# A change to a kernel

A Trainium2 kernel in Tile for eight cores. Each change is traced through the code before it is run; then its result is given, and at the end why.

## The inputs

From the reference program:

~~~python
D_MODEL = 1024
BATCH = 1
SEQ = 512
DEPTH = 1
CHUNK = 64
N_MIXERS = 2
N_GDN_LAYERS = (DEPTH + N_MIXERS - 1) // N_MIXERS
N_SB_LAYERS = DEPTH // N_MIXERS
GDN_HEAD_DIM = 128
GDN_QK_HEADS = D_MODEL // GDN_HEAD_DIM
GDN_V_HEADS = 2 * GDN_QK_HEADS
GDN_KEY_DIM = GDN_QK_HEADS * GDN_HEAD_DIM
GDN_VAL_DIM = GDN_V_HEADS * GDN_HEAD_DIM
GDN_CONV_DIM = 2 * GDN_KEY_DIM + GDN_VAL_DIM
GDN_IN_DIM = GDN_CONV_DIM + GDN_VAL_DIM + 2 * GDN_V_HEADS
CONV_WIDTH = 4
SB_HEAD_DIM = 64
SB_HEADS = D_MODEL // SB_HEAD_DIM
Q_BLOCK = 128
FFN_HIDDEN = -(-(8 * D_MODEL) // (3 * 256)) * 256
EPS = 1e-6
kernel_name = "hybrid_gdn_stickbreaking_trunk"
_drawn_inputs = setup_float32
def setup_float32(seed: int = 0) -> dict:
    key = jax.random.key(0)
    ks = jax.random.split(key, 20)
    nrm = jax.random.normal
    f32 = jnp.float32
    x = nrm(ks[0], (BATCH, SEQ, D_MODEL), f32)
    gdn_w_in = nrm(ks[1], (N_GDN_LAYERS, D_MODEL, GDN_IN_DIM), f32) * D_MODEL ** -0.5
    gdn_conv_w = nrm(ks[2], (N_GDN_LAYERS, GDN_CONV_DIM, CONV_WIDTH), f32) * CONV_WIDTH ** -0.5
    gdn_a_log = jnp.log(jax.random.uniform(ks[3], (N_GDN_LAYERS, GDN_V_HEADS), f32, 1.0, 16.0))
    dt = jnp.exp(jax.random.uniform(ks[4], (N_GDN_LAYERS, GDN_V_HEADS), f32,
                                    math.log(1e-3), math.log(1e-1)))
    gdn_dt_bias = dt + jnp.log(-jnp.expm1(-dt))
    gdn_norm_w = 1.0 + 0.02 * nrm(ks[5], (N_GDN_LAYERS, GDN_HEAD_DIM), f32)
    gdn_w_out = nrm(ks[6], (N_GDN_LAYERS, GDN_VAL_DIM, D_MODEL), f32) * GDN_VAL_DIM ** -0.5
    sb_w_qkv = nrm(ks[7], (N_SB_LAYERS, D_MODEL, 3 * D_MODEL), f32) * D_MODEL ** -0.5
    sb_w_o = nrm(ks[8], (N_SB_LAYERS, D_MODEL, D_MODEL), f32) * D_MODEL ** -0.5
    mix_norm_w = 1.0 + 0.02 * nrm(ks[9], (DEPTH, D_MODEL), f32)
    ffn_norm_w = 1.0 + 0.02 * nrm(ks[10], (DEPTH, D_MODEL), f32)
    ffn_w_gate = nrm(ks[11], (DEPTH, D_MODEL, FFN_HIDDEN), f32) * D_MODEL ** -0.5
    ffn_w_up = nrm(ks[12], (DEPTH, D_MODEL, FFN_HIDDEN), f32) * D_MODEL ** -0.5
    ffn_w_down = nrm(ks[13], (DEPTH, FFN_HIDDEN, D_MODEL), f32) * FFN_HIDDEN ** -0.5
    final_norm_w = 1.0 + 0.02 * nrm(ks[14], (D_MODEL,), f32)
    return {"x": x, "gdn_w_in": gdn_w_in, "gdn_conv_w": gdn_conv_w, "gdn_a_log": gdn_a_log,
            "gdn_dt_bias": gdn_dt_bias, "gdn_norm_w": gdn_norm_w, "gdn_w_out": gdn_w_out,
            "sb_w_qkv": sb_w_qkv, "sb_w_o": sb_w_o, "mix_norm_w": mix_norm_w,
            "ffn_norm_w": ffn_norm_w, "ffn_w_gate": ffn_w_gate, "ffn_w_up": ffn_w_up,
            "ffn_w_down": ffn_w_down, "final_norm_w": final_norm_w}
def setup_float32(seed=0):
    import zlib
    import numpy as np
    out = dict(_drawn_inputs(seed))
    spreads = {}
    factors = {'gdn_norm_w': 4.45, 'mix_norm_w': 2.993, 'ffn_norm_w': 4.415, 'final_norm_w': 2.871}
    for name, (base, spread) in spreads.items():
        noise = np.random.default_rng([zlib.crc32(name.encode()), seed]).standard_normal(out[name].shape)
        drawn = base * np.exp(spread * noise) if base else spread * noise
        out[name] = __import__('jax').numpy.asarray(drawn.astype(out[name].dtype))
    for name, factor in factors.items():
        out[name] = (out[name] * factor).astype(out[name].dtype)
    return out
def setup_inputs():
    return {k: jnp.asarray(v).astype(jnp.bfloat16) for k, v in setup_float32(0).items()}
~~~

## The kernel

This version passes the check below. Parts that the changes do not touch are left out, as marked.

~~~python
import contextlib
from concourse import mybir, masks
import concourse.bass as bass
from concourse.kernels.custom_comms import mesh
from concourse.kernels.custom_comms.operand import DstId, remote_transfer
from concourse.libnrt import PhysicalAddress, get_dma_mask_from_physical, logical_to_physical_core_id
AF = mybir.ActivationFunctionType
ALU = mybir.AluOpType
BF = mybir.dt.bfloat16
F32 = mybir.dt.float32
G8 = [list(range(8))]
EPS = 1e-6
def input_shard_spec():
    return {
        "ffn_w_gate": (None, None, "hbm"),
        "ffn_w_up": (None, None, "hbm"),
        "ffn_w_down": (None, "hbm", None),
    }
def bc(ap, axis, n):
    a = ap.unsqueeze(axis)
    shp = list(a.shape)
    shp[axis] = n
    return a.broadcast_to(shp)
def phys(arm, rank):
    return logical_to_physical_core_id(arm.logical - arm.logical % 8 + rank, arm.node_id_4 & 1, trn_type="TRN2")
def send(cc, arm, rank, pieces):
    to = phys(arm, rank)
    mask = get_dma_mask_from_physical(arm.pa.phys, to)
    pa = PhysicalAddress.from_phys(to)
    for src, dst, sem in pieces:
        cc.remote_dma_fused([remote_transfer(dst_ids=[DstId(rid=pa.rid, pnc=pa.pnc)], dma_engine_mask=mask, remote_sem=sem.sem, src=src, dst=dst)])
def incs_at(arm, rank, senders):
    return sum(get_dma_mask_from_physical(phys(arm, r), phys(arm, rank)).bit_count() for r in senders)
def kernel(tc, ins, outs):
    nc = tc.nc
    V, S, P, T = nc.vector, nc.scalar, nc.gpsimd, nc.tensor
    x = ins["x"][0]
    w_in = ins["gdn_w_in"][0].rearrange("(k p) n -> p k n", p=128)
    with tc.sbuf_pool(name="sb", bufs=1) as sb, tc.psum_pool(name="ps", bufs=8) as pp:
        def tl(shape, dt, name, tag=None):
            if tag:
                return sb.tile(shape, dt, name=name, tag=tag)
            return sb.tile(shape, dt, name=name)
        def bank(name, dt=F32, shape=None, tag="t"):
            return pp.tile(shape or [128, 512], dt, name=name, tag=tag, bufs={"t": 4, "f": 3, "s": 1}[tag])
# ... lines 46 to 83 left out
        G = [(0, 4), (4, 8), (8, 11)]
# ... lines 85 to 90 left out
        def loadd(i, n, tag):
            t = tl([128, n, 1024], BF, f"wd{i}", tag)
            for j in range(n):
                wd[i + j] = t[:, j]
                nc.sync.dma_start(t[:, j], wdr[:, i + j, :])
        HS = [slice(0, 64), slice(64, 128)]
        E = mybir.EngineType
        v42 = lambda t: t.rearrange("p (n h) -> p n h", h=2)
        idb = tl([128, 128], BF, "idb")
# ... lines 100 to 110 left out
        nw = tl([128, 28], F32, "nw")
# ... lines 112 to 120 left out
        def mkdg(eng, g):
            eng.tensor_tensor(dg[:, g], bc(idb[:], 1, 4), bc(cw[:, g, :], 2, 128), ALU.mult)
        def proj(gi, w, tag="f"):
            p = bank("pproj", tag=tag)
            for k in range(8):
                T.matmul(p[:], w[:, k, :], hT[:, k, :], start=(k == 0), stop=(k == 7))
            V.tensor_tensor(pj[:, gi, 3:515], p[:], rb[:], ALU.mult)
        def dummy(n):
            for _ in range(n):
                T.matmul(pwarm[:], warm[:, 0:128], warm[:], start=True, stop=True)
        b16 = tl([128, 128], BF, "b16")
        b32 = tl([128, 128], BF, "b32")
        def blockdiag(b, n):
            nb_ = 128 // n
            P.memset(b[:], 1.0)
            v = b[:].rearrange("p (a f) -> p a f", f=n)
            P.affine_select(out=v, in_=v, compare_op=ALU.is_ge, fill=0.0, base=0, pattern=[[-n, nb_], [0, n]], channel_multiplier=1)
            P.affine_select(out=v, in_=v, compare_op=ALU.is_ge, fill=0.0, base=n - 1, pattern=[[n, nb_], [0, n]], channel_multiplier=-1)
        with tc.manual_schedule(engines={E.PE, E.Activation, E.DVE, E.Pool}):
# ... lines 140 to 144 left out
            V.memset(pj[:, :, 0:3], 0.0)
            masks.make_identity(nc, idb[:])
            P.memset(mhalf[:], -0.5)
            P.memset(Ub[:], 1.0)
# ... lines 149 to 154 left out
            dummy(6)
            pnw = bank("pnw", BF, [128, 28], "f")
            pt = {}
            for hf in range(2):
                for kk in range(2):
                    pt[hf, kk] = bank(f"pt{hf}{kk}", BF, [128, 4, 256])
            def xtr(n):
                for k in range(8):
                    T.transpose(pt[n // 2, k // 4][:, k % 4, (n % 2) * 128 : (n % 2) * 128 + 128], xt[n][:, k * 128 : (k + 1) * 128], idb[:])
            def xsq(n):
                junk = sb.tile([128, 1024], BF, name="junk", bufs=1)
                S.activation(junk[:], xt[n][:], AF.Square, scale=1.0 / 32, accum_out=ssx[:, n : n + 1])
            def xr(a, b):
                P.tensor_scalar(ssx[:, a:b], ssx[:, a:b], EPS, None, ALU.add)
                P.tensor_tensor(rx[:, a:b], ssx[:, a:b], mhalf[:, a:b], ALU.pow)
            def xev(eng, hf, k):
                cs = slice(hf * 256, hf * 256 + 256)
                src = pt[hf, k // 4][:, k % 4, :]
                if eng is S:
                    S.activation(hT[:, k, cs], src, AF.Copy, scale=nw[:, 20 + k : 21 + k])
                else:
                    V.tensor_scalar(hT[:, k, cs], src, nw[:, 20 + k : 21 + k], None, ALU.mult)
            xtr(0)
            T.transpose(pnw[:, 20:28], mxn[:], idb[0:8, 0:8])
            junk0 = tl([128, 1024], BF, "junk0", "QT")
            V.scalar_tensor_tensor(junk0[:], xt[0][:], 1.0 / 1024, xt[0][:], ALU.mult, ALU.mult, accum_out=ssx[:, 0:1])
            V.tensor_copy(nw[:, 20:28], pnw[:, 20:28])
            xtr(1)
            P.tensor_tensor(Lb[:], BDb[:], Ub[:], ALU.subtract)
            P.memset(mi[:], 0.0)
            P.memset(ms[:], 0.0)
            for hs in HS:
                P.affine_select(out=ms[hs], in_=ms[hs], compare_op=ALU.is_gt, fill=-30000.0, base=0, pattern=[[-1, 64]], channel_multiplier=1)
            for k in range(8):
# ... lines 189 to 192 left out
            xsq(2)
            for hs in HS:
                P.affine_select(out=mi[hs], in_=mi[hs], compare_op=ALU.is_ge, fill=-30000.0, base=0, pattern=[[1, 64]], channel_multiplier=-1)
            blockdiag(b16, 16)
# ... lines 197 to 201 left out
            xr(3, 4)
            for hs in HS:
                P.tensor_copy(L64[hs], Lb[hs, hs])
            for k in range(4, 8):
# ... lines 206 to 208 left out
            V.tensor_tensor(rxl[:], rx[:], rxh[:], ALU.subtract)
            for hs in HS:
                P.tensor_copy(U64[hs], Ub[hs, hs])
            P.memset(halfb[:], 0.0)
# ... lines 213 to 219 left out
            P.memset(mplus[:], 0.5)
            for hs in HS:
                P.tensor_copy(m16[hs], b16[hs, hs])
                P.tensor_copy(id64[hs], idb[hs, hs])
                P.tensor_tensor(m32[hs], b32[hs, hs], b16[hs, hs], ALU.subtract)
                P.tensor_tensor(m64[hs], ones[hs, hs], b32[hs, hs], ALU.subtract)
# ... lines 226 to 228 left out
            def kproj(hf, ks):
                cs = slice(hf * 256, hf * 256 + 256)
                for k in ks:
                    T.matmul(pk_[:, cs], wk[:, k, :], hT[:, k, cs], start=(k == 0), stop=(k == 7))
            def baproj(hf):
                for n in (2 * hf, 2 * hf + 1):
                    for k in range(8):
                        T.matmul(pba[:, n, :], hT[:, k, n * 128 : (n + 1) * 128], wba[:, k, :], start=(k == 0), stop=(k == 7))
            def rbmm(ns):
                for n in ns:
                    T.matmul(prb[:, n * 128 : (n + 1) * 128], rxh[:, n : n + 1].broadcast_to([128, 128]), idb[:], start=True, stop=False)
                    T.matmul(prb[:, n * 128 : (n + 1) * 128], rxl[:, n : n + 1].broadcast_to([128, 128]), idb[:], start=False, stop=True)
            kproj(0, range(8))
            baproj(0)
# ... lines 243 to 246 left out
            pEi = bank("pEi", F32, [128, 8, 64])
            T.matmul(pEs[:], idb[:], bc(ms[:], 1, 8), start=True, stop=False)
            T.matmul(pEi[:], idb[:], bc(mi[:], 1, 8), start=True, stop=False)
            u = tl([128, 2, 4, 2], F32, "u")
            V.tensor_tensor(u[:, 0], pba[:, :, 2:4], bc(rx[:], 2, 2), ALU.mult)
            V.scalar_tensor_tensor(u[:, 1], pba[:, :, 0:2], -1.0, bc(rx[:], 2, 2), ALU.mult, ALU.mult)
            V.tensor_tensor(u[:, 0], u[:, 0], bc(dt_b[:], 1, 4), ALU.add)
            uf = u[:].rearrange("p a n h -> p (a n h)")
            ua = tl([128, 16], F32, "ua")
            V.scalar_tensor_tensor(ua[:], uf, -1.0, uf, ALU.mult, ALU.max)
            for hf in range(2):
                cs = slice(hf * 256, hf * 256 + 256)
                S.activation(rb[:, cs], prb[:, cs], AF.Copy)
                V.tensor_tensor(pj[:, 1, 3 + hf * 256 : 259 + hf * 256], pk_[:, cs], rb[:, cs], ALU.mult)
            eA = tl([128, 2], F32, "eA")
# ... lines 262 to 265 left out
            sp = tl([128, 16], F32, "sp")
            V.scalar_tensor_tensor(sp[:], uf, 0.0, ua[:], ALU.max, ALU.add)
            g = tl([128, 8], F32, "g")
            gb = tl([128, 8], BF, "gb")
            gl = tl([128, 8], BF, "gl")
            lb = tl([128, 2, 8], BF, "lb")
            V.scalar_tensor_tensor(v42(gb[:]), v42(sp[:, 0:8]), -1.0, bc(eA[:], 1, 4), ALU.mult, ALU.mult)
            gL = tl([128, 8, 64], BF, "gL", "BT")
            gU = tl([128, 8, 64], BF, "gU", "W2")
            st = tl([128, 7, 8], F32, "st")
# ... lines 276 to 285 left out
            pck = bank("pck")
            kth = tl([128, 512], F32, "kth", "W1")
            kT = tl([128, 512], BF, "kT", "kT")
            sqk = tl([128, 512], BF, "sqk")
            c0, c1 = slice(0, 256), slice(256, 512)
            bv = [bank("pv0"), None]
            def vproj(h, ks):
                for k in ks:
                    T.matmul(bv[h][:], wv[:, k, 128 * h : 128 * h + 128], hT[:, k, :], start=(k == 0), stop=(k == 7))
# ... lines 295 to 299 left out
            for i in range(2):
                T.matmul(pEs[:], idb[:], bc(lb[:, i], 2, 64), start=False, stop=False)
            vproj(0, range(2, 3))
            T.matmul(pEs[:], Ub[:], gL[:], start=False, stop=True)
            vproj(0, range(3, 4))
            ex = tl([128, 7, 8], F32, "ex")
# ... lines 306 to 313 left out
            S.activation(Es[:], pEs[:], AF.Exp)
            V.scalar_tensor_tensor(kT[:, c0], kth[:, c0], 1.0, pck[:, c0], ALU.add, ALU.mult)
            V.scalar_tensor_tensor(kT[:, c1], kth[:, c1], 1.0, pck[:, c1], ALU.add, ALU.mult)
            V.tensor_tensor(sqk[:, c0], kT[:, c0], kT[:, c0], ALU.mult)
            S.activation(sqk[:, c1], kT[:, c1], AF.Square)
            for n in range(4):
                for c in range(2):
                    ks = kT[:, n * 128 + c * 64 : n * 128 + c * 64 + 64]
                    T.matmul(pKK[HS[c], n, :], ks, ks, start=True, stop=True)
            vproj(0, range(4, 5))
            for n in range(4):
                T.matmul(psk[:, n : n + 1], sqk[:, n * 128 : (n + 1) * 128], ones[:, 0:1], start=True, stop=True)
            for i, lh in enumerate((Ub[:], BDb[:], halfb[:, 0, :], halfb[:, 1, :])):
                T.matmul(pst[:, 8 * i : 8 * i + 8], lh, gb[:], start=True, stop=False)
                T.matmul(pst[:, 8 * i : 8 * i + 8], lh, gl[:], start=False, stop=True)
            T.matmul(pEi[:], Lb[:], gU[:], start=False, stop=True)
            pkr = bank("pkr", BF, [128, 4, 128])
            for n in range(4):
                T.transpose(pkr[:, n, :], kT[:, n * 128 : (n + 1) * 128], idb[:])
            vproj(0, range(5, 8))
            bv[1] = None
            Esv = Es[:].rearrange("p (n h) j -> p n h j", h=2)
            V.tensor_scalar(rk2[:], psk[:], -1.0, -4 * EPS, ALU.mult, ALU.add)
            V.reciprocal(rk2[:], rk2[:])
            def mkN(i):
                for n in (2 * i, 2 * i + 1):
                    V.scalar_tensor_tensor(Ns[i][:, 2 * (n % 2) : 2 * (n % 2) + 2, :], bc(pKK[:, n, :], 1, 2), rk2[:, n : n + 1], Esv[:, n], ALU.mult, ALU.mult)
            mkN(0)
            V.tensor_copy(st[:, 0:4, :].rearrange("p a b -> p (a b)"), pst[:, 0:32])
            V.tensor_tensor(st[:, 6], st[:, 0], st[:, 5], ALU.add)
            V.tensor_tensor(st[:, 4], st[:, 1], st[:, 0], ALU.subtract)
            mkN(1)
# ... lines 346 to 348 left out
            nbg = tl([128, 8], BF, "nbg")
            S.activation(kr[:], pkr[:], AF.Copy)
            S.activation(Ei[:].rearrange("p n h j -> p (n h) j"), pEi[:], AF.Exp)
            S.activation(ex[:].rearrange("p a b -> p (a b)"), st[:].rearrange("p a b -> p (a b)"), AF.Exp)
            S.preload_act_table_set("silu_and_others")
            P.tensor_scalar(rk[:], rk2[:], -1.0, None, ALU.mult)
            P.tensor_tensor(rk[:], rk[:], mplus[:], ALU.pow)
            kbn = tl([128, 8, 128], BF, "kbn", "kbn")
            dE = tl([128, 8, 64], BF, "dE")
            def mm(out, lhsT, rhs, start=True, stop=True):
                for m in range(4):
                    for c in range(2):
                        T.matmul(out[HS[c], m, :], lhsT[HS[c], m, :], rhs[HS[c], m, :], start=start, stop=(start or m == 3))
            def pb(name, dt=F32):
                return bank(name, dt, [128, 4, 64])
            D = [dict(N=Ns[i]) for i in range(2)]
            kd = tl([128, 8, 128], BF, "kd", "kd")
            def tstep(name, f, eng, add=None):
                def run():
                    ps_ = []
# ... lines 369 to 372 left out
                    for i in range(2):
                        t = tl([128, 4, 64], BF, f"{name}_{i}")
                        if add == "I":
                            V.tensor_tensor(t[:], ps_[i][:], bc(id64[:], 1, 4), ALU.add)
                        elif add:
                            V.tensor_tensor(t[:], ps_[i][:], D[i][add][:], ALU.add)
                        elif eng[i] == "S":
                            S.activation(t[:], ps_[i][:], AF.Copy)
                        else:
                            V.tensor_copy(t[:], ps_[i][:])
                        D[i][name] = t
                return run
            def first():
                ps_ = []
                for i in range(2):
# ... lines 388 to 390 left out
                    for m in range(4):
                        for c in range(2):
                            T.transpose(pNT[HS[c], m, :], Ns[i][HS[c], m, :], idb[HS[c], HS[c]])
                    for nm in ("N16", "T1", "N16T", "NT", "B32T", "B64T"):
                        d[nm] = tl([128, 4, 64], BF, f"{nm}_{i}")
# ... lines 396 to 399 left out
                V.tensor_copy(exb[:].rearrange("p a b -> p (a b)"), ex[:].rearrange("p a b -> p (a b)"))
                V.tensor_tensor(v42(nbg[:]), v42(ex[:, 6]), bc(rk2[:], 2, 2), ALU.mult)
                P.tensor_tensor(kbn[:].rearrange("p (n h) d -> p n h d", h=2), bc(kr[:], 2, 2), bc(v42(nbg[:]), 3, 128), ALU.mult)
                P.tensor_tensor(dE[:], bc(id64[:], 1, 8), bc(exb[:, 0], 2, 64), ALU.mult)
                for i in range(2):
                    S.activation(D[i]["NT"][:], ps_[i][:], AF.Copy)
                for i in range(2):
                    d = D[i]
                    V.tensor_tensor(d["T1"][:], d["N16"][:], bc(id64[:], 1, 4), ALU.add)
                for i in range(2):
                    P.tensor_tensor(D[i]["B32T"][:], D[i]["NT"][:], bc(m32[:], 1, 4), ALU.mult)
            def pool3():
                for i in range(2):
                    P.tensor_tensor(D[i]["B64T"][:], D[i]["NT"][:], bc(m64[:], 1, 4), ALU.mult)
            def e_q():
                V.tensor_tensor(pj[:, 0, 3:515], bq[0][:], rb[:], ALU.mult)
            bq = []
            def u_q(ks):
                def f():
                    if not bq:
                        bq.append(bank("pq", tag="f"))
                    for k in ks:
                        T.matmul(bq[0][:], wq[:, k, :], hT[:, k, :], start=(k == 0), stop=(k == 7))
                return f
            def e_kd(m):
                S.activation(kd[:, m, :], kr[:, m // 2, :], AF.Copy, scale=ex[:, 4, m : m + 1])
            W1 = tl([128, 8, 128], BF, "W1", "W1")
            W2 = tl([128, 8, 64], BF, "W2", "W2")
            GT = tl([128, 8, 128], BF, "GT", "GT")
            BT = tl([128, 8, 64], BF, "BT", "BT")
            def mmw(p, lhsT, rhs, i, start=True):
                for m in range(4):
                    for c in range(2):
                        T.matmul(p[HS[c], m, :], lhsT[HS[c], m, :], rhs[HS[c], 4 * i + m, :], start=start, stop=(start or m == 3))
            def w1(i):
                p = bank("pW1", F32, [128, 4, 128])
                mmw(p, D[i]["T5"], kd, i)
                S.activation(W1[:, 4 * i : 4 * i + 2, :], p[:, 0:2], AF.Copy)
                V.tensor_copy(W1[:, 4 * i + 2 : 4 * i + 4, :], p[:, 2:4])
            def w2(i):
                p = pb("pW2")
                mmw(p, D[i]["T5"], ATf, i)
                S.activation(W2[:, 4 * i : 4 * i + 4, :], p[:], AF.Copy)
            def gt(i):
                p = bank("pGT", F32, [128, 4, 128])
                mmw(p, D[i]["X2"], W1, i)
                for a in (0, 2):
                    V.tensor_tensor(GT[:, 4 * i + a : 4 * i + a + 2, :], p[:, a : a + 2], W1[:, 4 * i + a : 4 * i + a + 2, :], ALU.add)
            def bt(i):
                p = pb("pBT")
                mmw(p, D[i]["X2"], W2, i)
                V.tensor_tensor(BT[:, 4 * i : 4 * i + 4, :], p[:], W2[:, 4 * i : 4 * i + 4, :], ALU.add)
            crit = [
                first,
                tstep("P2", lambda p, d: mm(p, d["N16T"], d["N16"]), "VS"),
                tstep("P2T", lambda p, d: mm(p, d["N16"], d["N16T"]), "SV"),
                tstep("P4", lambda p, d: mm(p, d["P2T"], d["P2"]), "VS"),
                tstep("P4T", lambda p, d: mm(p, d["P2"], d["P2T"]), "SV"),
                tstep("T2", lambda p, d: mm(p, d["P2T"], d["T1"]), "V", "T1"),
                tstep("P8T", lambda p, d: mm(p, d["P4"], d["P4T"]), "V", "I"),
                tstep("T3", lambda p, d: mm(p, d["P4T"], d["T2"]), "V", "T2"),
                tstep("T4", lambda p, d: mm(p, d["P8T"], d["T3"]), "VS"),
                tstep("T4T", lambda p, d: mm(p, d["T3"], d["P8T"]), "SV"),
                tstep("X", lambda p, d: mm(p, d["B32T"], d["T4"]), "VS"),
                tstep("T5", lambda p, d: mm(p, d["T4T"], d["X"]), "V", "T4"),
                tstep("X2", lambda p, d: mm(p, d["B64T"], d["T5"]), "VS"),
            ]
            qT = tl([128, 512], BF, "qT", "qT")
            qr = tl([128, 4, 128], BF, "qr")
            AT = tl([128, 4, 2, 64], BF, "AT")
            ATf = AT[:].rearrange("p n h j -> p (n h) j")
            sqq = tl([128, 512], BF, "sqq")
            s2 = tl([128, 4], F32, "s2")
            vsc = tl([128, 8], BF, "vsc")
            vh = tl([128, 4, 2, 128], BF, "vh", "vh")
            vb = tl([128, 8, 128], BF, "vb", "vb")
            sz = tl([128, 4, 256], BF, "sz", "sz")
            B = {}
            def u_qconv():
                B["pcq"] = p = bank("pcq", tag="f")
                for j in range(4):
                    T.matmul(p[:], dg[:, 0, j, :], pj[:, 0, j : j + 512], start=(j == 0), stop=(j == 3))
            def e_qconv():
                S.activation(qT[:], B["pcq"][:], AF.Silu)
                P.tensor_tensor(sqq[:], qT[:], qT[:], ALU.mult)
            def u_qk():
                B["pQK"] = p = bank("pQK", F32, [128, 4, 64], "f")
                for n in range(4):
                    for c in range(2):
                        cs = slice(n * 128 + c * 64, n * 128 + c * 64 + 64)
                        T.matmul(p[HS[c], n, :], kT[:, cs], qT[:, cs], start=True, stop=True)
                B["pqr"] = p = bank("pqr", BF, [128, 4, 128], "f")
                for n in range(4):
                    T.transpose(p[:, n, :], qT[:, n * 128 : (n + 1) * 128], idb[:])
            qk_s = tl([128, 4, 64], BF, "qk_s")
            def e_qk():
                S.activation(qk_s[:], B["pQK"][:], AF.Copy)
                S.activation(qr[:], B["pqr"][:], AF.Copy)
                V.tensor_tensor(AT[:], bc(qk_s[:], 2, 2), Ei[:], ALU.mult)
            def u_psq():
                for n in range(4):
                    T.matmul(psm[:, 128 + n : 129 + n], sqq[:, n * 128 : (n + 1) * 128], ones[:, 0:1], start=True, stop=True)
            def e_psq():
                V.tensor_scalar(s2[:], psm[:, 128:132], EPS, 128.0 * EPS, ALU.add, ALU.mult)
            def e_v0():
                V.tensor_tensor(pj[:, 2, 3:515], bv[0][:], rb[:], ALU.mult)
            def e_v1():
                V.tensor_tensor(pj[:, 3, 3:515], bv[1][:], rb[:], ALU.mult)
            def u_v1(ks):
                def f():
                    if bv[1] is None:
                        bv[1] = bank("pv1", tag="f")
                    vproj(1, ks)
                return f
            def u_vconv(half):
                def f():
                    B["pvc", half] = p = bank("pvc", F32, [128, 2, 2, 128], "f")
                    for h in range(2):
                        for n2 in range(2):
                            n = half * 2 + n2
                            for j in range(4):
                                T.matmul(p[:, n2, h, :], pj[:, 2 + h, n * 128 + j : n * 128 + j + 128], dg[:, 2 + h, j, :], start=(j == 0), stop=(j == 3))
                return f
            def e_vconv(half):
                if half == 0:
                    V.tensor_tensor(v42(vsc[:]), v42(ex[:, 5]), bc(rk[:], 2, 2), ALU.mult)
                S.activation(vh[:, half * 2 : half * 2 + 2], B["pvc", half][:], AF.Silu)
                ms_ = slice(4 * half, 4 * half + 4)
                P.tensor_tensor(vb[:, ms_], vh[:, half * 2 : half * 2 + 2].rearrange("p n h d -> p (n h) d"), bc(vsc[:, ms_], 2, 128), ALU.mult)
            def u_z(n, part):
                def f():
                    if part == 0:
                        B["pz", n] = bank("pz", F32, [128, 256], "f")
                    for k in range(4 * part, 4 * part + 4):
                        T.matmul(B["pz", n][:], hT[:, k, n * 128 : (n + 1) * 128], wz[:, k, :], start=(k == 0), stop=(k == 7))
                return f
            def e_za(n):
                S.activation(sz[:, n, :], B["pz", n][:], AF.Silu, scale=rx[:, n : n + 1])
            nop = lambda: None
            def u_nw():
                pnw = B["pnw"] = bank("pnw2", BF, [128, 28], "f")
                T.transpose(pnw[:, 0:17], nrm[:], idb[0:17, 0:17])
            def seq(*fs):
                def f():
                    for g_ in fs:
                        g_()
                return f
            kds = lambda *ms_: (lambda: [e_kd(m) for m in ms_])
            fill = [
                (u_v1(range(0, 3)), e_v0),
                (u_v1(range(3, 6)), nop),
                (seq(u_v1(range(6, 8)), u_q(range(0, 1))), seq(e_v1, pool3)),
                (u_q(range(1, 4)), nop),
                (u_q(range(4, 8)), seq(e_q, kds(0, 1))),
                (u_vconv(0), nop),
                (nop, seq(lambda: e_vconv(0), kds(2, 3))),
                (u_vconv(1), nop),
                (u_qconv, seq(e_qconv, lambda: e_vconv(1), kds(4))),
                (u_z(0, 0), nop),
                (u_qk, kds(5, 6)),
                (u_z(0, 1), seq(e_qk, kds(7))),
                (nop, nop),
            ]
            pend = nop
            for c_, (uu, ee) in zip(crit, fill):
                c_()
                pend()
                uu()
                pend = ee
            pend()
            for i in range(4):
                loadd(i, 1, f"xt{i}")
            QT = tl([128, 2, 8, 64], BF, "QT", "QT")
            MT = tl([128, 2, 8, 128], BF, "MT", "MT")
            def op_M(i):
                p = [bank("pMT", F32, [128, 4, 128]) for _ in range(2)]
                for m in range(4):
                    for c in range(2):
                        T.matmul(p[c][:, m, :], kbn[HS[c], 4 * i + m, :], GT[HS[c], 4 * i + m, :], start=True, stop=True)
                for c in ((1, 0) if i == 0 else (0, 1)):
                    o_ = MT[:, c, 4 * i : 4 * i + 4, :]
                    if c:
                        V.tensor_copy(o_, p[c][:])
                    else:
                        S.activation(o_, p[c][:], AF.Copy)
            def op_Q(i):
                p = [bank("pQT", F32, [128, 4, 64], "f") for _ in range(2)]
                for m in range(4):
                    mm_ = 4 * i + m
                    for c in range(2):
                        T.matmul(p[c][:, m, :], qr[HS[c], mm_ // 2, :], dE[HS[c], mm_, :], start=True, stop=False)
                    for c in range(2):
                        T.matmul(p[c][:, m, :], kbn[HS[c], mm_, :], BT[HS[c], mm_, :], start=False, stop=True)
                for c in (1, 0):
                    S.activation(QT[:, c, 4 * i : 4 * i + 4, :], p[c][:], AF.Copy)
            Ss = [None, None]
            hist = []
            og = tl([128, 8, 128], BF, "og", "og")
            oT = tl([128, 2, 512], BF, "oT", "oT")
            oss = tl([128, 8], F32, "oss")
            orr = tl([128, 8], F32, "orr")
            GV = {}
            def op_GV(ch):
                if ch > 6:
                    return
                n, c = ch // 2, ch % 2
                GV[ch] = p = bank("pGV", F32, [128, 2, 128])
                for h in range(2):
                    T.matmul(p[:, h, :], GT[HS[c], 2 * n + h, :], vb[HS[c], 2 * n + h, :], start=(h == 0), stop=(ch == 0 and h == 1))
            def chain(ch):
                n, c = ch // 2, ch % 2
                hist.append(list(Ss))
                if ch == 7:
                    return
                p = GV[ch]
                if ch > 0:
                    for h in range(2):
                        T.matmul(p[:, h, :], MT[:, c, 2 * n + h, :], Ss[h][:], start=False, stop=(h == 1))
                for h in range(2):
                    m = 2 * n + h
                    Sn = sb.tile([128, 128], BF, name=f"S{h}_{ch}")
                    if ch > 0:
                        V.scalar_tensor_tensor(Sn[:], Ss[h][:], ex[:, 2 + c, m : m + 1], p[:, h, :], ALU.mult, ALU.add)
                    else:
                        V.tensor_copy(Sn[:], p[:, h, :])
                    Ss[h] = Sn
                if ch >= 1:
                    op_GV(ch + 2)
            def outmm(n):
                B["po", n] = po = bank("po", F32, [128, 2, 128], "f" if n < 1 else "t")
                for h in range(2):
                    for c in range(2):
                        T.matmul(po[HS[c], h, :], BT[HS[c], 2 * n + h, :], vb[HS[c], 2 * n + h, :], start=(h == 0), stop=(n == 0 and c == 0 and h == 1))
                for c in range(2):
                    if n == 0 and c == 0:
                        continue
                    for h in range(2):
                        T.matmul(po[HS[c], h, :], QT[:, c, 2 * n + h, :], hist[2 * n + c][h][:], start=False, stop=(h == 1))
            def outa(n):
                po = B["po", n]
                for h in range(2):
                    m = 2 * n + h
                    jk = sb.tile([128, 128], BF, name="jk", bufs=2)
                    S.activation(jk[:], po[:, h, :], AF.Square, scale=128.0**-0.5, accum_out=oss[:, m : m + 1])
                ms2 = slice(2 * n, 2 * n + 2)
                V.tensor_scalar(orr[:, ms2], oss[:, ms2], s2[:, n : n + 1], None, ALU.add)
                P.tensor_tensor(orr[:, ms2], orr[:, ms2], mhalf[:, 0:2], ALU.pow)
            def outb(n):
                po = B["po", n]
                for h in range(2):
                    m = 2 * n + h
                    V.scalar_tensor_tensor(og[:, m, :], po[:, h, :], orr[:, m : m + 1], sz[:, n, h * 128 : h * 128 + 128], ALU.mult, ALU.mult)
            def outc(n):
                p = bank("poT", BF, [128, 2, 128])
                for h in range(2):
                    T.transpose(p[:, h, :], og[:, 2 * n + h, :], idb[:])
                S.activation(oT[:, :, n * 128 : (n + 1) * 128], p[:], AF.Copy, scale=nw[:, 16:17])
            z = lambda n, part: u_z(n, part)()
            def dummy2(n):
                for _ in range(n):
                    T.matmul(B["pw2"][:], warm[:, 0:128], warm[:], start=True, stop=True)
            w1(0)
            w1(1)
            w2(0)
            e_za(0)
            w2(1)
            gt(0)
            z(1, 0)
            u_psq()
            bt(0)
            op_GV(0)
            op_GV(1)
            op_M(0)
            chain(0)
            e_psq()
            gt(1)
            z(1, 1)
            chain(1)
            e_za(1)
            bt(1)
            u_nw()
            V.tensor_copy(nw[:, 0:17], B["pnw"][:, 0:17])
            op_GV(2)
            z(2, 0)
            chain(2)
            op_M(1)
            z(2, 1)
            e_za(2)
            chain(3)
            op_Q(0)
            chain(4)
            outmm(0)
            outa(0)
            op_Q(1)
            chain(5)
            outmm(1)
            outa(1)
            z(3, 0)
            chain(6)
            z(3, 1)
            e_za(3)
            outmm(2)
            outb(0)
            outa(2)
            chain(7)
            outmm(3)
            B["pw2"] = bank("pwarm2", tag="f")
            dummy2(2)
            outb(1)
            outa(3)
            outc(0)
            outc(1)
            outb(2)
            dummy2(1)
            outc(2)
            outb(3)
            outc(3)
            dummy2(7)
            yOt = tl([128, 8, 512], BF, "yO", "wz")
            yO = [yOt[:, 0:4], yOt[:, 4:8]]
            rO = tl([128, 8], F32, "rO")
            P.memset(yOt[:, 0:4], 0.0)
            V.memset(yOt[:, 4:8], 0.0)
            P.memset(rO[:], 0.0)
            S.preload_act_table_set("sqrt_and_others")
        oA = tl([128, 8, 2, 64], BF, "oA")
        mesh.tile_mesh_alltoall_device(tc, oA[:], oT[:], "R p h (S t) -> S p R h t", replica_groups=G8)
        loadd(10, 1, "oT")
        for i, tg_ in enumerate(("wv", "dg", "pj")):
            loadd(4 + 2 * i, 2, tg_)
        epsb = tl([128, 1], F32, "epsb")
        P.memset(epsb[:], EPS)
        with tc.manual_schedule(engines={E.PE, E.Activation, E.DVE}):
            pxo = bank("pxo", BF, [128, 8, 64], "f")
            for k in range(8):
                T.transpose(pxo[:, k, :], xo[:, k * 128 : (k + 1) * 128], idb[0:64, 0:64])
            xoT = tl([128, 8, 64], BF, "xoT")
            S.activation(xoT[:], pxo[:], AF.Copy)
            x1 = tl([128, 8, 64], F32, "x1")
            x2 = tl([128, 8, 64], F32, "x2")
            sqx = tl([128, 8, 64], BF, "sqx")
            sqy = tl([128, 8, 64], BF, "sqy")
            rP = tl([128, 2, 64], F32, "rP")
            h2 = [tl([128, 2, 2, 64], BF, f"h2_{j}") for j in range(4)]
            pn = bank("pn", F32, [128, 64], "s")
            def normmm(j):
                for c in (2 * j, 2 * j + 1):
                    T.matmul(pn[:], ones[:], sqx[:, c, :], start=(c == 0), stop=(c == 7))
            for j in range(4):
                js = slice(2 * j, 2 * j + 2)
                px1 = bank("px1", F32, [128, 2, 64])
                for c in range(2):
                    cc_ = 2 * j + c
                    for r in range(8):
                        for h in range(2):
                            T.matmul(px1[:, c, :], wo[:, 2 * r + h, cc_ * 128 : (cc_ + 1) * 128], oA[:, r, h, :], start=(r == 0 and h == 0), stop=(r == 7 and h == 1))
                if j:
                    normmm(j - 1)
                V.tensor_tensor(x1[:, js], px1[:], xoT[:, js], ALU.add)
                V.tensor_tensor(h2[j][:, 0], x1[:, js], bc(nw[:, 2 * j : 2 * j + 2], 2, 64), ALU.mult)
                S.activation(sqx[:, js], x1[:, js], AF.Square)
        yA = [tl([128, 2, 64], BF, f"yA_{j}", ("vh", "vb", "sz", "rb")[j]) for j in range(4)]
# ... lines 762 to 767 left out
        act = [tl([128, b - a, 128], BF, f"act{i}", ("kT", "qT", "Es")[i]) for i, (a, b) in enumerate(G)]
        yb = [tl([128, 2, 2, 64], BF, f"yb_{j}", ("kd", "kbn", "QT", "GT")[j]) for j in range(4)]
        rbf = tl([128, 128], BF, "rbf")
        with tc.manual_schedule(engines={E.PE, E.Activation, E.DVE}):
            pgu = {}
            for gi in range(3):
                for kind in "gu":
                    pgu[gi, kind] = bank("pgu", F32, [128, 4, 128], "t" if gi < 2 else "f")
            def gmm(gi, kind, ks):
                lo, hi = G[gi]
                w = (wg if kind == "g" else wu)[gi]
                for a in range(hi - lo):
                    for k in ks:
                        T.matmul(pgu[gi, kind][:, a, :].rearrange("p (r t) -> p r t", t=64), w[:, k, a * 128 : a * 128 + 128], h2[k // 2][:, :, k % 2, :], start=(k == 0 and a == 0), stop=(k == 7 and a == hi - lo - 1))
# ... lines 782 to 793 left out
        with tc.manual_schedule(engines={E.PE, E.Activation, E.DVE}):
# ... lines 795 to 797 left out
            def gate(gi):
                n = G[gi][1] - G[gi][0]
                gmm(gi, "g", range(2, 8))
                tg = tl([128, 4, 128], F32, "tg", "MT")
                sg = sb.tile([128, 4, 128], BF, name="sg", bufs=1)
                srs[gi] = sb.tile([128, 4, 128], BF, name="sr", bufs=2)
                V.tensor_tensor(tg[:, 0:n], pgu[gi, "g"][:, 0:n], bc(rPf, 1, n), ALU.mult)
                S.activation(sg[:, 0:n], tg[:, 0:n], AF.Silu)
                V.tensor_tensor(srs[gi][:, 0:n], sg[:, 0:n], bc(rbf[:], 1, n), ALU.mult)
            def up(gi):
                n = G[gi][1] - G[gi][0]
                gmm(gi, "u", range(2, 8))
                V.tensor_tensor(act[gi][:], pgu[gi, "u"][:, 0:n], srs[gi][:, 0:n], ALU.mult)
# ... lines 811 to 818 left out
            def down(j, gs, half=(0, 1)):
                if j not in py:
                    py[j] = bank("py", F32, [128, 2, 128])
                for c in half:
                    cs = slice((2 * j + c) * 128, (2 * j + c) * 128 + 128)
                    for gi in gs:
                        for i in range(*G[gi]):
                            T.matmul(py[j][:, c, :], wd[i][:, cs], act[gi][:, i - G[gi][0], :], start=(i == 0 and c == 0), stop=(i == 10 and c == 1))
            def dev(j):
                if j % 2 == 0:
                    V.tensor_copy(yb[j][:].rearrange("p s c t -> p c s t"), py[j][:].rearrange("p c (s t) -> p c s t", t=64))
                else:
                    S.activation(yb[j][:].rearrange("p s c t -> p c s t"), py[j][:].rearrange("p c (s t) -> p c s t", t=64), AF.Copy)
            def xadd(j):
                V.tensor_tensor(x1[:, 2 * j : 2 * j + 2], yb[j][:, 0], x1[:, 2 * j : 2 * j + 2], ALU.add)
            down(0, (0, 1))
            down(0, (2,))
# ... lines 836 to 840 left out
        def y_sends(arm, js):
            send(cc, arm, arm.logical % 8 ^ 1, [(yb[j][:, 1], yA[j][:], cc.sems[5 + j]) for j in js])
        def y_waits(js):
            for j in js:
                cc.wait_inc(cc.sems[5 + j], 16, acquire=[yA[j][:]])
        def g_sends(arm, js):
            me = arm.logical % 8
            send(cc, arm, 0, [(yo[j % 2][HS[j // 2]], yO[me // 4][HS[j // 2], me % 4, 256 * (j % 2) : 256 * (j % 2) + 256], cc.sems[9]) for j in js])
        yo = [tl([128, 256], BF, f"yo_{j}") for j in range(2)]
        y2 = tl([128, 8, 64], BF, "y2")
        rc = tl([128, 1], F32, "rc")
        pf_ = {}
        def ysum(j):
            js = slice(2 * j, 2 * j + 2)
            V.tensor_tensor(x2[:, js], yA[j][:], x1[:, js], ALU.add)
            S.activation(sqy[:, js], x2[:, js], AF.Square)
            V.tensor_tensor(y2[:, js], x2[:, js], bc(nw[:, 8 + 2 * j : 10 + 2 * j], 2, 64), ALU.mult)
        def ynorm(j):
            for c in (2 * j, 2 * j + 1):
                for a in range(2):
                    T.matmul(pnc[HS[a], :], sqy[:, c, :], ones[:, 0:1], start=(c == 0), stop=(c == 7))
        def ytr(j):
            if j % 2 not in pf_:
                pf_[j % 2] = bank(f"pfin{j % 2}", BF, [128, 2, 128], "t")
            for c in (2 * j, 2 * j + 1):
                T.transpose(pf_[j % 2][HS[j // 2], c % 2, :], y2[:, c, :], idb[:])
        def yev(j, dve):
            hs = HS[j // 2]
            ev = pf_[j % 2][hs].rearrange("p a b -> p (a b)")
            if dve:
                V.tensor_copy(yo[j % 2][hs], ev)
            else:
                S.activation(yo[j % 2][hs], ev, AF.Copy)
        for arm in tc.SwitchCoreId([E.Pool], n=256):
            y_sends(arm, (0, 1))
# ... lines 876 to 885 left out
        with tc.manual_schedule(engines={E.PE, E.Activation, E.DVE}):
# ... lines 887 to 889 left out
            ytr(0)
            yev(0, False)
            ynorm(1)
            ytr(1)
            yev(1, True)
            down(3, (0, 1, 2), (1,))
            dev(3)
# ... lines 897 to 899 left out
            ytr(2)
            yev(2, False)
        for arm in tc.SwitchCoreId([E.Pool], n=256):
            g_sends(arm, (0, 1))
            y_sends(arm, (3,))
        y_waits((3,))
        with tc.manual_schedule(engines={E.PE, E.Activation, E.DVE}):
# ... lines 907 to 909 left out
            S.activation(rc[:], pnc[:], AF.Sqrt, scale=1.0 / 1024, bias=epsb[:, 0:1])
            yev(3, True)
            V.reciprocal(rc[:], rc[:])
        for arm in tc.SwitchCoreId([E.Pool], n=256):
# ... lines 914 to 920 left out
        for lo, hi in ((0, 3), (3, 8)):
            for q in range(lo, hi):
                sl = yO[q // 4][:, q % 4]
                if q == 2:
                    nc.scalar.activation(sl, sl, AF.Copy, scale=rO[:, q : q + 1])
                else:
                    nc.vector.tensor_scalar(sl, sl, rO[:, q : q + 1], None, ALU.mult)
            nc.sync.dma_start(ov[0][:, lo:hi], yOt[0:64, lo:hi])
            nc.scalar.dma_start(ov[1][:, lo:hi], yOt[64:128, lo:hi])
~~~

## The check

Each version is built for the chip and then run in the instruction-level simulator with its race detector on. The run must end, and the outputs must be finite and agree with the reference within bounds. A version can fail by a data race, a semaphore race, a deadlock, NaN or inf, wrong values, a read of memory that it has not written, or a refusal by the build. The simulator fills memory that was never written with NaN and refuses most reads of bytes that still belong to an earlier tile. Tile gives a tile its slot at its first write; tiles of one tag take their slots in the order in which the code first writes them, while other ready work may be reordered; a deadlock over slots is found when the kernel is built. The race detector takes semaphore waits and drains, with what follows from them, as order. Queue order serves between TensorE's matmuls and transposes, except in the row-tile case below; on another engine it does not order a compute instruction's write after an earlier compute instruction's read, whatever the distance. It also counts as data races, when nothing orders them, two engines on one PSUM bank and 32-partition quadrant, reads included; two matmuls from different row tiles of one tiling mode into one bank and quadrant; and two Pool instructions in which different Q7 cores both read or both write the same 16 partitions, the cores being counted from each operand's start partition. A wait on an engine's compute instruction covers its earlier compute instructions. Most reads of SBUF or PSUM bytes last written under another tensor's name are refused, padding included.

## Change 1, to the kernel above

~~~diff
--- before.py
+++ after.py
@@ -442,9 +442,10 @@
                 S.activation(W2[:, 4 * i : 4 * i + 4, :], p[:], AF.Copy)
             def gt(i):
                 p = bank("pGT", F32, [128, 4, 128])
-                mmw(p, D[i]["X2"], W1, i)
-                for a in (0, 2):
-                    V.tensor_tensor(GT[:, 4 * i + a : 4 * i + a + 2, :], p[:, a : a + 2], W1[:, 4 * i + a : 4 * i + a + 2, :], ALU.add)
+                T.matmul(p[:], idb[:], W1[:, 4 * i : 4 * i + 4, :], start=True, stop=False)
+                mmw(p, D[i]["X2"], W1, i, start=False)
+                S.activation(GT[:, 4 * i : 4 * i + 2, :], p[:, 0:2], AF.Copy)
+                V.tensor_copy(GT[:, 4 * i + 2 : 4 * i + 4, :], p[:, 2:4])
             def bt(i):
                 p = pb("pBT")
                 mmw(p, D[i]["X2"], W2, i)
@@ -547,17 +548,17 @@
             kds = lambda *ms_: (lambda: [e_kd(m) for m in ms_])
             fill = [
                 (u_v1(range(0, 3)), e_v0),
-                (u_v1(range(3, 6)), nop),
+                (u_v1(range(3, 6)), kds(0, 1)),
                 (seq(u_v1(range(6, 8)), u_q(range(0, 1))), seq(e_v1, pool3)),
-                (u_q(range(1, 4)), nop),
-                (u_q(range(4, 8)), seq(e_q, kds(0, 1))),
+                (u_q(range(1, 4)), kds(2, 3)),
+                (u_q(range(4, 8)), seq(e_q, kds(4, 5))),
                 (u_vconv(0), nop),
-                (nop, seq(lambda: e_vconv(0), kds(2, 3))),
-                (u_vconv(1), nop),
-                (u_qconv, seq(e_qconv, lambda: e_vconv(1), kds(4))),
+                (nop, seq(lambda: e_vconv(0), kds(6, 7))),
+                (u_vconv(1), lambda: e_vconv(1)),
+                (u_qconv, e_qconv),
                 (u_z(0, 0), nop),
-                (u_qk, kds(5, 6)),
-                (u_z(0, 1), seq(e_qk, kds(7))),
+                (u_qk, e_qk),
+                (u_z(0, 1), nop),
                 (nop, nop),
             ]
             pend = nop
@@ -572,26 +573,18 @@
             QT = tl([128, 2, 8, 64], BF, "QT", "QT")
             MT = tl([128, 2, 8, 128], BF, "MT", "MT")
             def op_M(i):
-                p = [bank("pMT", F32, [128, 4, 128]) for _ in range(2)]
-                for m in range(4):
-                    for c in range(2):
-                        T.matmul(p[c][:, m, :], kbn[HS[c], 4 * i + m, :], GT[HS[c], 4 * i + m, :], start=True, stop=True)
                 for c in ((1, 0) if i == 0 else (0, 1)):
-                    o_ = MT[:, c, 4 * i : 4 * i + 4, :]
-                    if c:
-                        V.tensor_copy(o_, p[c][:])
-                    else:
-                        S.activation(o_, p[c][:], AF.Copy)
-            def op_Q(i):
-                p = [bank("pQT", F32, [128, 4, 64], "f") for _ in range(2)]
+                    p = bank("pMT", F32, [128, 4, 128])
+                    for m in range(4):
+                        T.matmul(p[:, m, :], kbn[HS[c], 4 * i + m, :], GT[HS[c], 4 * i + m, :], start=True, stop=True)
+                    S.activation(MT[:, c, 4 * i : 4 * i + 4, :], p[:], AF.Copy)
+            def op_Q(i, c):
+                p = bank("pQT", F32, [128, 4, 64], "f")
                 for m in range(4):
                     mm_ = 4 * i + m
-                    for c in range(2):
-                        T.matmul(p[c][:, m, :], qr[HS[c], mm_ // 2, :], dE[HS[c], mm_, :], start=True, stop=False)
-                    for c in range(2):
-                        T.matmul(p[c][:, m, :], kbn[HS[c], mm_, :], BT[HS[c], mm_, :], start=False, stop=True)
-                for c in (1, 0):
-                    S.activation(QT[:, c, 4 * i : 4 * i + 4, :], p[c][:], AF.Copy)
+                    T.matmul(p[:, m, :], qr[HS[c], mm_ // 2, :], dE[HS[c], mm_, :], start=True, stop=False)
+                    T.matmul(p[:, m, :], kbn[HS[c], mm_, :], BT[HS[c], mm_, :], start=False, stop=True)
+                S.activation(QT[:, c, 4 * i : 4 * i + 4, :], p[:], AF.Copy)
             Ss = [None, None]
             hist = []
             og = tl([128, 8, 128], BF, "og", "og")
@@ -661,52 +654,54 @@
             w1(0)
             w1(1)
             w2(0)
+            z(1, 0)
+            gt(0)
+            w2(1)
+            gt(1)
             e_za(0)
-            w2(1)
-            gt(0)
-            z(1, 0)
-            u_psq()
-            bt(0)
             op_GV(0)
+            op_M(0)
             op_GV(1)
-            op_M(0)
             chain(0)
-            e_psq()
-            gt(1)
             z(1, 1)
+            op_GV(2)
             chain(1)
             e_za(1)
-            bt(1)
-            u_nw()
-            V.tensor_copy(nw[:, 0:17], B["pnw"][:, 0:17])
-            op_GV(2)
+            bt(0)
             z(2, 0)
             chain(2)
             op_M(1)
+            u_psq()
+            e_psq()
+            u_nw()
+            V.tensor_copy(nw[:, 0:17], B["pnw"][:, 0:17])
+            chain(3)
             z(2, 1)
+            bt(1)
+            chain(4)
             e_za(2)
-            chain(3)
-            op_Q(0)
-            chain(4)
+            op_Q(0, 1)
+            op_Q(0, 0)
+            z(3, 0)
+            chain(5)
             outmm(0)
+            op_Q(1, 0)
             outa(0)
-            op_Q(1)
-            chain(5)
-            outmm(1)
-            outa(1)
-            z(3, 0)
+            op_Q(1, 1)
             chain(6)
             z(3, 1)
             e_za(3)
+            outmm(1)
+            outa(1)
+            outb(0)
             outmm(2)
-            outb(0)
             outa(2)
             chain(7)
             outmm(3)
             B["pw2"] = bank("pwarm2", tag="f")
             dummy2(2)
+            outa(3)
             outb(1)
-            outa(3)
             outc(0)
             outc(1)
             outb(2)
~~~

### Trace

1. The hunks, in order.
   - `gt(i)`: the addition of `W1` moves from VectorE into PSUM, through an `idb` matmul with `start=True` followed by `mmw(..., start=False)`. Evacuation splits into ScalarE (m 0:2) and VectorE (m 2:4). Bank `pGT`, tag `t`.
   - `fill`: the `e_kd` pieces move earlier, `e_vconv(1)` moves ahead of `u_qconv`, and `e_qk` moves one slot earlier. Banks of tag `f`.
   - `op_M`: one `pMT` bank at a time, with ScalarE doing both copies.
   - `op_Q(i, c)`: one `pQT` bank per call.
   - Tail: the order of `gt`, `bt`, `op_M`, `op_Q`, `z`, `chain`, `outmm`, `outa`, `outb`, `u_psq` and `u_nw` changes.

2. `gt` arithmetic. `T.matmul(p[:], idb[:], W1[:, 4*i:4*i+4, :], start=True, stop=False)` has K=128, M=128 and N=4*128=512 fp32, exactly one 2 KiB bank. It writes identity times `W1`, so every element of all four quadrants holds `W1` with its written-bit set. `mmw` then adds X2ᵀ·W1 for m=0..3 and c=0,1 with `start=False`. By the Trainium skill's PSUM page a matmul without the first flag adds where the bit is set, and nothing in `mmw` clears a bit. The result is X2ᵀW1 + W1, as before; the bf16 `W1` times 1.0 is exact in fp32.

3. Do row tiles clash in `pGT`? The c=0 matmuls use rows 0-63 and output partitions 0-63; the c=1 ones use rows 64-127 and partitions 64-127. Different row tiles therefore never share a quadrant. The `idb` matmul has the full 128 rows, which is another tiling mode, and the stated check concerns row tiles of one mode. TensorE matmuls complete in program order, so the seed lands first.

4. Stop flags in `mmw`: with `start=False`, stop is set at m=3 only, once for c=0 and once for c=1. The last write to partitions 0-63 is (m=3, c=0) and the last to 64-127 is (m=3, c=1). Neither half is written after its own stop.

5. Can ScalarE and VectorE collide on `pGT`? `S.activation(... p[:, 0:2] ...)` and `V.tensor_copy(... p[:, 2:4])` read one bank and the same quadrants, which would be a collision if simultaneous. No schedule line separates them, but both go through the one tile `p`, and the framework serialises two engines on one bank within a tensor. The reads are therefore ordered by a semaphore. The two GT writes are disjoint columns.

6. `e_kd` earlier. It reads `kr` and `ex[:, 4, m]`. Both are ScalarE outputs printed before `crit` starts (`S.activation(kr[:], ...)`, `S.activation(ex[:]...)`), so the data exist. New trips: m 0,1 run in slot 2, m 2,3 in slot 4, m 4,5 in slot 5, m 6,7 in slot 7; all eight are written once, before `w1(0)`. Could an earlier tile of tag `kd` still be live, for instance one read by `u_q`? Any such tile would be in left-out lines; the printed ones with that tag are `kd` itself and the later `yb_0`. The printed code gives no conflict.

7. Tag `f` (3 banks) through `fill`.
   - Slot 0 takes `pv1`; slot 2 takes `pq`; slot 3 frees `pv1` by `e_v1`; slot 5 frees `pq` by `e_q` and takes `pvc` 0.
   - Slot 7 frees `pvc` 0 and takes `pvc` 1. Slot 8 runs `e_vconv(1)` before `u_qconv`, so `pvc` 1 is freed and `pcq` taken.
   - Slot 9 frees `pcq` and takes `pz` 0. Slot 10 takes `pQK` and `pqr`: three live. Slot 11 runs `e_qk` and frees two.
   - The count never exceeds three. `vsc` is still made in `e_vconv(0)` at slot 7, before half 1 uses it. `AT` is ready before `w2(0)`.

8. Pool order. The `vb` half 1 product now precedes the `sqq` product. Both cover partitions 0-127 from start 0, so each core keeps its own 16 partitions and the two share no operand bytes.

9. `op_M`. For i=0 the loop goes c=1, then c=0. Each trip takes a fresh `pMT`, four matmuls from one row tile only, then a ScalarE copy. No bank receives two row tiles without an evacuation and release between them. `MT[:, c, 4i:4i+4]` is covered for both c.

10. Tag `t` (4 banks) in the tail. `w1`, `w2` and both `gt` hold one bank each and are evacuated in program order. Then:
   - `op_GV(0)` live, `op_M(0)` passes through, `op_GV(1)` live; `chain(0)` frees GV0 and issues no further GV since `ch >= 1` is false. `op_GV(2)` makes GV1, GV2.
   - `chain(1)` frees GV1 and takes GV3; `bt(0)` uses a third bank. `chain(2)` frees GV2 and takes GV4; `op_M(1)` then needs one or two more, four at most.
   - `chain(3)` takes GV5, `chain(4)` takes GV6, `chain(5)` calls `op_GV(7)`, which returns. `chain(6)` empties them.
   - `po` 1, 2, 3 follow, with `outa(3)` and `outb(1)` before `outc(0)`: three plus one `poT`.
   
   No wait is on something later in PE order. `psm` has its tag in left-out lines. If it were in `t`, its printed life to `e_psq` would still leave room: GV2, GV3, pBT, or GV3, GV4, one `pMT` at a time.

11. Tag `f` in the tail. `pz` 0 and `pz` 1 are live until `e_za(0)` and `e_za(1)`. Then `pz` 2 plus `pnw2`, the latter freed by its copy; `e_za(2)` frees `pz` 2. `op_Q(0,1)` and `op_Q(0,0)` take two; `pz` 3 follows. `outmm(0)` takes `po` 0, so `pz` 3 and `po` 0 leave one bank. `op_Q(1,0)` uses it; its ScalarE copy precedes `outa(0)`. Does `op_Q(1,1)` then have a bank? Yes, the one that copy released. `outb(0)` frees `po` 0, `e_za(3)` frees `pz` 3, and `pwarm2` fits.

12. Operands before use.
   - `chain(1)` needs MT c=1 of m 0,1; `chain(2)` and `chain(3)` need m 2,3: `op_M(0)` precedes them. `chain(4)` needs i=1, and `op_M(1)` follows `chain(2)`.
   - `op_GV(4)` inside `chain(2)` reads GT from `gt(1)`, done earlier.
   - `op_Q(0, ·)` reads BT of `bt(0)`, and `op_Q(1, ·)` reads that of `bt(1)`.
   - `outmm(0)` reads `hist[1]`; `outmm(1)` reads `hist[2]`, `hist[3]`; `outmm(2)` reads `hist[4]`, `hist[5]` and QT of i=1; `outmm(3)` comes after `chain(7)` appended `hist[7]`.
   - `s2` from `e_psq` precedes `outa(0)`; `nw[:, 16]` precedes `outc(0)`; `outb(0)` and `outb(1)` precede `outc(0)` and `outc(1)`.

13. In `op_Q` each m does `start=True` for `qr`·`dE`, then adds `kbn`·`BT` at once. The next m's first flag clears bits of finished columns only, not data. Both matmuls use the same row tile c.

14. Weighing. Every bank count closes, all data precede their reads, and tile tags keep their order: `yOt` on `wz` is first written after `z(3, 1)`. The riskiest new access is the mixed seed and accumulate in `pGT`; the `start=True` `idb` matmul over the whole bank closes it. The residual doubt is the left-out history of tag `kd`. The forecast is a pass.

Verdict before the run: it passes the check (chance of passing: 85 in 100).

### Result

The version passed the check.

## Why change 1 passed

A near version deadlocked:

~~~text
concourse.bass_interp.DeadlockException: Deadlock detected!
Tile pQT_1166 (needed by I-1168, InstMatmult from kernel.py::586) is waiting for a slot of tag 'f' of pool 'ps' (bufs=3); all of that tag's slots are held by pQT_1165, po_1158, pz_1147.
If the tiles on a line above must be live at the same time, raise bufs= for their tag or give some of them another tag.
Core 0, ins I-1169, InstMatmult from kernel.py::588 deadlocked waiting for instruction I-1168, InstMatmult from kernel.py::586 to start in instruction I-1169
Core 0, ins I-1170, InstMatmult from kernel.py::588 deadlocked waiting for instruction I-1169, InstMatmult from kernel.py::588 to start in instruction I-1170
[cut]
~~~

From that version to this one:

~~~diff
--- before.py
+++ after.py
@@ -579,14 +579,11 @@
                         T.matmul(p[:, m, :], kbn[HS[c], 4 * i + m, :], GT[HS[c], 4 * i + m, :], start=True, stop=True)
                     S.activation(MT[:, c, 4 * i : 4 * i + 4, :], p[:], AF.Copy)
-            def op_Q(i):
-                p = [bank("pQT", F32, [128, 4, 64], "f") for _ in range(2)]
+            def op_Q(i, c):
+                p = bank("pQT", F32, [128, 4, 64], "f")
                 for m in range(4):
                     mm_ = 4 * i + m
-                    for c in range(2):
-                        T.matmul(p[c][:, m, :], qr[HS[c], mm_ // 2, :], dE[HS[c], mm_, :], start=True, stop=False)
-                    for c in range(2):
-                        T.matmul(p[c][:, m, :], kbn[HS[c], mm_, :], BT[HS[c], mm_, :], start=False, stop=True)
-                for c in (1, 0):
-                    S.activation(QT[:, c, 4 * i : 4 * i + 4, :], p[c][:], AF.Copy)
+                    T.matmul(p[:, m, :], qr[HS[c], mm_ // 2, :], dE[HS[c], mm_, :], start=True, stop=False)
+                    T.matmul(p[:, m, :], kbn[HS[c], mm_, :], BT[HS[c], mm_, :], start=False, stop=True)
+                S.activation(QT[:, c, 4 * i : 4 * i + 4, :], p[:], AF.Copy)
             Ss = [None, None]
             hist = []
@@ -684,10 +681,12 @@
             chain(4)
             e_za(2)
-            op_Q(0)
+            op_Q(0, 1)
+            op_Q(0, 0)
             z(3, 0)
             chain(5)
             outmm(0)
-            op_Q(1)
+            op_Q(1, 0)
             outa(0)
+            op_Q(1, 1)
             chain(6)
             z(3, 1)
~~~

The tightest place is tag `f`, with three banks, around `outmm(0)`. By then `z(3, 0)` has opened `pz` 3, which only `e_za(3)` frees, after `z(3, 1)` and `chain(6)`. `outmm(0)` opens `po` 0, which `outb(0)` frees later still. One bank is left.

`op_Q(1, 0)` takes it with `p = bank("pQT", F32, [128, 4, 64], "f")`, and `S.activation(QT[:, c, 4 * i : 4 * i + 4, :], p[:], AF.Copy)` ends that tile's use inside the same call. `op_Q(1, 1)` then reuses the bank, so the TensorE queue never waits on anything issued after it.

The near version's `op_Q(1)` stood at the same point but opened two `pQT` banks and interleaved them over c before either copy. Its message lists exactly this set: `pQT_1166` waits for tag `f` while `pQT_1165`, `po_1158` and `pz_1147` hold all three slots. `pQT_1165` could not be released, because its remaining matmuls stood behind the blocked one; `pz` and `po` were held for work later in the code. The rule, from the message and the printed order, is that at most three `f` tiles may be live in a manually scheduled stretch. One bank per call respects it.

The trace in hindsight. The forecast was right. Step 11 decided it: it counted `pz` 3 and `po` 0, found one bank left, and had `op_Q(1,1)` take the bank that the copy in `op_Q(1,0)` released. The near version's message names the same holders. Step 6 rested partly on left-out lines for tag `kd`, and step 10 on the unprinted tag of `psm`; the pass settles both doubts for the simulator. It also clears the `pGT` seeding of steps 2 to 5 there, but no chip run is shown.

To carry over. When a reordering makes several PSUM tiles of one tag overlap, list at each first write the tiles whose last access, write or read, comes later in the code, and check that a helper opening two banks at once still fits the tag's bufs.
